# Moving the B0 gather of the S5 input tables from GpSimd to ScalarE, with its transpose and evacuation moved to the K-matmul step

A Trainium2 kernel in raw Bass, reviewed for correctness before it was run.

## The reference

~~~python
import math
import jax, jax.numpy as jnp
from jax import lax
import numpy as np
D_MODEL = 2048
BATCH = 1
SEQ = 1024
DEPTH = 1
DEC_BATCH = 8
DEC_SEQ = 1
PAST_LEN = 256
PAGE_SIZE = 128
SSM_WIDTH = D_MODEL // 2
SSM_GROUP_SIZE = 16
SSM_GROUPS = SSM_WIDTH // SSM_GROUP_SIZE
SSM_STATE = 64
DT_MIN = 1e-3
DT_MAX = 1e-1
SB_HEAD_DIM = 128
SB_WIDTH = D_MODEL // 2
SB_HEADS = SB_WIDTH // SB_HEAD_DIM
SB_SCALE = 1.0 / math.sqrt(SB_HEAD_DIM)
SB_BIAS_LO = -7.0
SB_BIAS_HI = -5.0
Q_BLOCK = 128
RMS_EPS = 1e-6
SPLITS = (SSM_WIDTH, 2 * SSM_WIDTH, 2 * SSM_WIDTH + SB_WIDTH, 2 * SSM_WIDTH + 2 * SB_WIDTH,
          2 * SSM_WIDTH + 3 * SB_WIDTH, 2 * SSM_WIDTH + 4 * SB_WIDTH,
          2 * SSM_WIDTH + 4 * SB_WIDTH + D_MODEL)
N_IN = 2 * SSM_WIDTH + 4 * SB_WIDTH + 2 * D_MODEL
kernel_name = 'hybrid_s5_stickbreaking_gated_step'
def rmsnorm(x, g):
    xf = x.astype(jnp.float32)
    y = xf * lax.rsqrt(jnp.mean(xf * xf, axis=-1, keepdims=True) + RMS_EPS)
    return (y * g.astype(jnp.float32)).astype(x.dtype)
def s5_scan(u, h0, A_re, A_im, log_dt, B_re, B_im, C_re, C_im, D):
    f32 = jnp.float32
    b, L, _ = u.shape
    uf = u.astype(f32).reshape(b, L, SSM_GROUPS, SSM_GROUP_SIZE)
    lam = lax.complex(A_re.astype(f32), A_im.astype(f32))
    dt = jnp.exp(log_dt.astype(f32))[:, None]
    a_bar = jnp.exp(lam * dt)
    b_bar = ((a_bar - 1.0) / lam)[:, :, None] * lax.complex(B_re.astype(f32), B_im.astype(f32))
    bu = jnp.einsum('blgc,gpc->blgp', uf.astype(jnp.complex64), b_bar)
    bu = bu.at[:, 0].add(a_bar[None] * h0)
    a_seq = jnp.broadcast_to(a_bar, bu.shape)
    def combine(left, right):
        a_l, b_l = left
        a_r, b_r = right
        return a_l * a_r, a_r * b_l + b_r
    _, h = lax.associative_scan(combine, (a_seq, bu), axis=1)
    c = lax.complex(C_re.astype(f32), C_im.astype(f32))
    y = jnp.real(jnp.einsum('blgp,gcp->blgc', h, c)) + D.astype(f32).reshape(SSM_GROUPS, SSM_GROUP_SIZE) * uf
    return y.reshape(b, L, SSM_WIDTH), h[:, -1]
def sb_block(q_blk, pos_blk, k, v, k_pos, bias):
    z = jnp.einsum('bqhd,bkhd->bhqk', q_blk.astype(jnp.float32), k) * SB_SCALE + bias[None, :, None, None]
    valid = k_pos[None, :] < pos_blk[:, None]
    log_keep = jnp.where(valid, -jax.nn.softplus(z), 0.0)
    later = lax.cumsum(log_keep, axis=3, reverse=True) - log_keep
    w = jnp.where(valid, jnp.exp(jax.nn.log_sigmoid(z) + later), 0.0)
    return jnp.einsum('bhqk,bkhd->bqhd', w, v)
def sb_sweep(q, k, v, q_pos, k_pos, bias):
    b, lq, h, d = q.shape
    qb = min(Q_BLOCK, lq)
    nb = -(-lq // qb)
    pad = nb * qb - lq
    qp = jnp.pad(q, ((0, 0), (0, pad), (0, 0), (0, 0)))
    pp = jnp.pad(q_pos, (0, pad))
    q_blocks = qp.reshape(b, nb, qb, h, d).transpose(1, 0, 2, 3, 4)
    pos_blocks = pp.reshape(nb, qb)
    kf = k.astype(jnp.float32)
    vf = v.astype(jnp.float32)
    bf = bias.astype(jnp.float32)
    o = lax.map(lambda blk: sb_block(blk[0], blk[1], kf, vf, k_pos, bf), (q_blocks, pos_blocks))
    o = o.transpose(1, 0, 2, 3, 4).reshape(b, nb * qb, h, d)[:, :lq]
    return o.astype(q.dtype)
def mixer_layer(x, h0, past_k, past_v, q_pos, k_pos, p):
    (norm_g, w_in, A_re, A_im, log_dt, B_re, B_im, C_re, C_im, D,
     glu_w, glu_b, sb_bias, w_branch_a, w_branch_b, w_out) = p
    b, L, _ = x.shape
    xn = rmsnorm(x, norm_g)
    proj = xn @ w_in
    u_a, z_a, q, k, v, z_b, g_a, g_b = jnp.split(proj, SPLITS, axis=-1)
    y_a, h_last = s5_scan(u_a, h0, A_re, A_im, log_dt, B_re, B_im, C_re, C_im, D)
    y_a = jax.nn.gelu(y_a, approximate=False)
    y_a = y_a * jax.nn.sigmoid(y_a @ glu_w.astype(jnp.float32) + glu_b.astype(jnp.float32))
    y_a = y_a.astype(x.dtype) * jax.nn.silu(z_a)
    q = q.reshape(b, L, SB_HEADS, SB_HEAD_DIM)
    k = k.reshape(b, L, SB_HEADS, SB_HEAD_DIM)
    v = v.reshape(b, L, SB_HEADS, SB_HEAD_DIM)
    k_all = jnp.concatenate([past_k.astype(k.dtype), k], axis=1)
    v_all = jnp.concatenate([past_v.astype(v.dtype), v], axis=1)
    o = sb_sweep(q, k_all, v_all, q_pos, k_pos, sb_bias).reshape(b, L, SB_WIDTH) * jax.nn.silu(z_b)
    merged = jax.nn.sigmoid(g_a) * (y_a @ w_branch_a) + jax.nn.sigmoid(g_b) * (o @ w_branch_b)
    return x + merged @ w_out, k, v, h_last
def setup_inputs(seed: int = 0) -> dict:
    key = jax.random.key(seed)
    ks = jax.random.split(key, 24)
    f32 = jnp.float32
    n_pages = PAST_LEN // PAGE_SIZE
    n_phys = (DEC_BATCH * n_pages * 5) // 4
    def nrm(k, shape, scale):
        return jax.random.normal(k, shape, f32) * scale
    x_prompt = nrm(ks[0], (BATCH, SEQ, D_MODEL), 1.0)
    x_sample = nrm(ks[1], (DEC_BATCH, DEC_SEQ, D_MODEL), 1.0)
    cache_k = nrm(ks[2], (DEPTH, n_phys, PAGE_SIZE, SB_HEADS, SB_HEAD_DIM), 1.0)
    cache_v = nrm(ks[3], (DEPTH, n_phys, PAGE_SIZE, SB_HEADS, SB_HEAD_DIM), 1.0)
    state_ssm_re = nrm(ks[4], (DEPTH, DEC_BATCH, SSM_GROUPS, SSM_STATE), 0.1)
    state_ssm_im = nrm(ks[5], (DEPTH, DEC_BATCH, SSM_GROUPS, SSM_STATE), 0.1)
    page_table = jax.random.permutation(ks[6], n_phys)[: DEC_BATCH * n_pages].reshape(DEC_BATCH, n_pages).astype(jnp.int32)
    norm_g = 1.0 + nrm(ks[7], (DEPTH, D_MODEL), 0.02)
    w_in = nrm(ks[8], (DEPTH, D_MODEL, N_IN), D_MODEL ** -0.5)
    n = jnp.arange(SSM_STATE, dtype=f32)
    ssm_A_re = -0.5 + nrm(ks[9], (DEPTH, SSM_GROUPS, SSM_STATE), 0.01)
    ssm_A_im = math.pi * n + nrm(ks[10], (DEPTH, SSM_GROUPS, SSM_STATE), 0.01)
    ssm_log_dt = jax.random.uniform(ks[11], (DEPTH, SSM_GROUPS), f32, math.log(DT_MIN), math.log(DT_MAX))
    ssm_B_re = nrm(ks[12], (DEPTH, SSM_GROUPS, SSM_STATE, SSM_GROUP_SIZE), (2 * SSM_GROUP_SIZE) ** -0.5)
    ssm_B_im = nrm(ks[13], (DEPTH, SSM_GROUPS, SSM_STATE, SSM_GROUP_SIZE), (2 * SSM_GROUP_SIZE) ** -0.5)
    ssm_C_re = nrm(ks[14], (DEPTH, SSM_GROUPS, SSM_GROUP_SIZE, SSM_STATE), (2 * SSM_STATE) ** -0.5)
    ssm_C_im = nrm(ks[15], (DEPTH, SSM_GROUPS, SSM_GROUP_SIZE, SSM_STATE), (2 * SSM_STATE) ** -0.5)
    ssm_D = nrm(ks[16], (DEPTH, SSM_WIDTH), 1.0)
    glu_w = nrm(ks[17], (DEPTH, SSM_WIDTH, SSM_WIDTH), SSM_WIDTH ** -0.5)
    glu_b = nrm(ks[18], (DEPTH, SSM_WIDTH), 0.01)
    sb_bias = jax.random.uniform(ks[23], (DEPTH, SB_HEADS), f32, SB_BIAS_LO, SB_BIAS_HI)
    w_branch_a = nrm(ks[19], (DEPTH, SSM_WIDTH, D_MODEL), SSM_WIDTH ** -0.5)
    w_branch_b = nrm(ks[20], (DEPTH, SB_WIDTH, D_MODEL), SB_WIDTH ** -0.5)
    w_out = nrm(ks[21], (DEPTH, D_MODEL, D_MODEL), D_MODEL ** -0.5)
    norm_f = 1.0 + nrm(ks[22], (D_MODEL,), 0.02)
    return {'x_prompt': x_prompt, 'x_sample': x_sample, 'cache_k': cache_k, 'cache_v': cache_v,
            'state_ssm_re': state_ssm_re, 'state_ssm_im': state_ssm_im, 'page_table': page_table,
            'norm_g': norm_g, 'w_in': w_in, 'ssm_A_re': ssm_A_re, 'ssm_A_im': ssm_A_im,
            'ssm_log_dt': ssm_log_dt, 'ssm_B_re': ssm_B_re, 'ssm_B_im': ssm_B_im,
            'ssm_C_re': ssm_C_re, 'ssm_C_im': ssm_C_im, 'ssm_D': ssm_D, 'glu_w': glu_w, 'glu_b': glu_b,
            'sb_bias': sb_bias, 'w_branch_a': w_branch_a, 'w_branch_b': w_branch_b, 'w_out': w_out,
            'norm_f': norm_f}
def reference(x_prompt, x_sample, cache_k, cache_v, state_ssm_re, state_ssm_im, page_table,
              norm_g, w_in, ssm_A_re, ssm_A_im, ssm_log_dt, ssm_B_re, ssm_B_im, ssm_C_re, ssm_C_im,
              ssm_D, glu_w, glu_b, sb_bias, w_branch_a, w_branch_b, w_out, norm_f):
    f32 = jnp.float32
    bp, seq = x_prompt.shape[0], x_prompt.shape[1]
    dec_b, dec_seq = x_sample.shape[0], x_sample.shape[1]
    n_pages = page_table.shape[1]
    past_len = n_pages * cache_k.shape[2]
    q_pos_p = jnp.arange(seq, dtype=jnp.int32)
    k_pos_p = q_pos_p
    q_pos_s = past_len + jnp.arange(dec_seq, dtype=jnp.int32)
    k_pos_s = jnp.arange(past_len + dec_seq, dtype=jnp.int32)
    hp, hs = x_prompt, x_sample
    kp_l, vp_l, ks_l, vs_l = [], [], [], []
    srp_l, sip_l, srs_l, sis_l = [], [], [], []
    for l in range(DEPTH):
        p = (norm_g[l], w_in[l], ssm_A_re[l], ssm_A_im[l], ssm_log_dt[l], ssm_B_re[l], ssm_B_im[l],
             ssm_C_re[l], ssm_C_im[l], ssm_D[l], glu_w[l], glu_b[l], sb_bias[l],
             w_branch_a[l], w_branch_b[l], w_out[l])
        h0_p = jnp.zeros((bp, SSM_GROUPS, SSM_STATE), jnp.complex64)
        empty = jnp.zeros((bp, 0, SB_HEADS, SB_HEAD_DIM), x_prompt.dtype)
        hp, kp, vp, sp = mixer_layer(hp, h0_p, empty, empty, q_pos_p, k_pos_p, p)
        past_k = cache_k[l][page_table].reshape(dec_b, past_len, SB_HEADS, SB_HEAD_DIM)
        past_v = cache_v[l][page_table].reshape(dec_b, past_len, SB_HEADS, SB_HEAD_DIM)
        h0_s = lax.complex(state_ssm_re[l].astype(f32), state_ssm_im[l].astype(f32))
        hs, ks_, vs_, ss = mixer_layer(hs, h0_s, past_k, past_v, q_pos_s, k_pos_s, p)
        kp_l.append(kp)
        vp_l.append(vp)
        ks_l.append(ks_)
        vs_l.append(vs_)
        srp_l.append(jnp.real(sp))
        sip_l.append(jnp.imag(sp))
        srs_l.append(jnp.real(ss))
        sis_l.append(jnp.imag(ss))
    y_prompt = rmsnorm(hp, norm_f)
    y_sample = rmsnorm(hs, norm_f)
    k_prompt = jnp.stack(kp_l, axis=0)
    v_prompt = jnp.stack(vp_l, axis=0)
    k_sample = jnp.stack(ks_l, axis=0)
    v_sample = jnp.stack(vs_l, axis=0)
    ssm_re_prompt = jnp.stack(srp_l, axis=0)
    ssm_im_prompt = jnp.stack(sip_l, axis=0)
    ssm_re_sample = jnp.stack(srs_l, axis=0)
    ssm_im_sample = jnp.stack(sis_l, axis=0)
    return (y_prompt, y_sample, k_prompt, v_prompt, k_sample, v_sample,
            ssm_re_prompt, ssm_im_prompt, ssm_re_sample, ssm_im_sample)
_drawn_inputs = setup_inputs
def setup_inputs(seed=0):
    import zlib
    import numpy as np
    out = dict(_drawn_inputs(seed))
    spreads = {}
    factors = {'norm_g': 2.775,
     'ssm_A_re': 16.585,
     'ssm_C_re': 8.0,
     'ssm_C_im': 7.305,
     'glu_b': 25.039,
     'sb_bias': 4.656,
     'norm_f': 7.849,
     'cache_k': 8.0,
     'cache_v': 8.0}
    for name, (base, spread) in spreads.items():
        noise = np.random.default_rng([zlib.crc32(name.encode()), seed]).standard_normal(out[name].shape)
        drawn = base * np.exp(spread * noise) if base else spread * noise
        out[name] = __import__('jax').numpy.asarray(drawn.astype(out[name].dtype))
    for name, factor in factors.items():
        out[name] = (out[name] * factor).astype(out[name].dtype)
    return out
~~~

## The kernel before

This version passed the check below.

Parts that the change does not touch are left out, as marked.

~~~python
import math
import numpy as np
import concourse.bass as bass
from concourse import mybir
F32 = mybir.dt.float32
F32R = mybir.dt.float32r
I32 = mybir.dt.int32
ALU = mybir.AluOpType
ACT = mybir.ActivationFunctionType
AX = mybir.AxisListType
P = 128
D_MODEL, SEQ, NEW = 2048, 1024, 8
TOK = SEQ + NEW
WIDTH = D_MODEL // 2
HEADS, HEAD = 8, 128
GROUPS, GC, STATE = 64, 16, 64
N_PAGES, PAGE = 2, 128
KT = D_MODEL // P
CK = 8
FT = WIDTH // P
NB = 3
NC = TOK // NB
CH = 8
NCH = SEQ // CH
HG = 4
EPS = 1e-6
SCALE = 1.0 / math.sqrt(HEAD)
NEG = -1e30
WORK = 10656
POOL_HALF = 62
B1, B2 = 5, 3
EARLY = B2 * P
LATE = (TOK - EARLY) // 2
DVE_A = 176
PRIMED = 1
TILES = 10
CHUNKS = 2 * TILES
PTS = 8 * TILES
U, Q, K, V, ZB, ZA, GB0, GB1, GA0, GA1 = range(TILES)
def weight_column(tile, i):
    at = {U: 0, ZA: 1, Q: 2, K: 3, V: 4, ZB: 5}
    if tile in at:
        return at[tile] * WIDTH + i * P
    base = 6 * WIDTH + (D_MODEL if tile in (GB0, GB1) else 0)
    return base + i * 2 * P + (P if tile in (GA1, GB1) else 0)
class Carve:
    def __init__(self, buf):
        self.buf, self.at = buf, 0
    def take(self, cols, parts=P):
        a = self.buf[0:parts, self.at:self.at + cols]
        self.at += cols
        assert self.at <= WORK, self.at
        return a
class Chain:
    def __init__(self, eng, sem, base=0):
        self.eng, self.sem, self.base, self.n = eng, sem, base, 0
# ... lines 57 to 61 left out
def build(stack, nc, x_prompt, x_sample, cache_k, cache_v, st_re, st_im, page_table, norm_g, w_in, A_re, A_im, log_dt,
          B_re, B_im, C_re, C_im, Dw, glu_w, glu_b, sb_bias, w_a, w_b, w_out, norm_f,
          y_prompt, y_sample, k_prompt, v_prompt, k_sample, v_sample, re_prompt, im_prompt, re_sample, im_sample):
    def sb(name, shape, dt=F32):
        return nc.alloc_sbuf_tensor(name, shape, dt)
    def sem(name):
        return nc.alloc_semaphore(name)
    def dram(name, shape):
        return nc.dram_tensor(name, shape, F32, kind="Internal").ap()
    x_at = (nc.sbuf_base + 31) // 32 * 32
    XH = sb("x_high", [P, KT, TOK], F32R)
    xl_at = (nc.sbuf_base + 31) // 32 * 32
    XL = sb("x_low", [P, KT, TOK], F32R)
# ... lines 75 to 84 left out
    work = sb("work", [P, WORK])
    ident = sb("ident", [P, P])
    cmask = sb("causal_mask", [P, P])
    tab = sb("s5_tables", [P, 7, GROUPS])
# ... lines 89 to 102 left out
    us_diag = sb("u_new_diagonal", [P, 2, HG * NEW])
    B0 = sb("first_inputs", [P, P])[:, :]
    pages = sb("pages", [1, NEW * N_PAGES], I32)
    acc = [nc.alloc_psum_tensor(f"acc{s}", [P, NB, 512], F32) for s in range(2)]
    side = nc.alloc_psum_tensor("side", [P, 2, 512], F32)
# ... lines 108 to 116 left out
    XB = 5
# ... lines 118 to 125 left out
    TS = 20
# ... lines 127 to 132 left out
    T = [tp[:, 64 * n:64 * n + 64] for n in range(17)] + [tab[:, n, :] for n in range(7)] + [tp[:, 64 * n:64 * n + 64] for n in range(17, TS)]
    X_BANKS = [(n % 2, n // 2 % 3) for n in range(KT)] + [((0, 2), (1, 2), (1, 0), (0, 1), (1, 1))[n % 5] for n in range(KT)]
# ... lines 135 to 146 left out
    m_flat = c.take(1024)
    M1 = m_flat[:, 0:512].rearrange("p (g q) -> p g q", g=HG)
    M2 = m_flat[:, 512:1024].rearrange("p (g q) -> p g q", g=HG)
    Kt = m_flat[0:GC, 0:HG * 15 * GC].rearrange("p (g q) -> p g q", g=HG)
    T1, T2 = m_flat[:, 0:512], m_flat[:, 512:1024]
    N1 = c.take(HG * 9 * GC).rearrange("p (g q) -> p g q", g=HG)
    N2 = c.take(HG * 9 * GC).rearrange("p (g q) -> p g q", g=HG)
    Er = c.take(512).rearrange("p (g j) -> p g j", g=HG)
    Ei = c.take(512).rearrange("p (g j) -> p g j", g=HG)
# ... lines 156 to 162 left out
    PT = [v_flat[:, 256 * n:256 * n + 256] for n in range(4)]
    SO = c.take(P, HG * NEW)
    Bc, Bm = c.take(HG * GC), c.take(HG * GC)
    BcX, BmX = Bc.rearrange("p (g c) -> p g c", g=HG), Bm.rearrange("p (g c) -> p g c", g=HG)
    h12 = c.take(2 * HG * NEW).rearrange("p (f g b) -> p f g b", f=2, g=HG)
# ... lines 168 to 171 left out
    fo = c.take(P, HG)
    B0T = c.take(P)
    c.at = WORK - (12 * HG + 6 * HG + NEW)
    pw = c.take(12 * HG)
    turn = c.take(6 * HG).rearrange("p (a g) -> p a g", a=6)
    u_new = c.take(NEW)
    TT = [work[:, turn_at + 256 * n:turn_at + 256 * n + 256] for n in range(4)]
# ... lines 179 to 188 left out
    M = [c.take(TOK) for _ in range(FT)]
# ... lines 190 to 201 left out
    SLOT, USE = (0, 1, 2, 3, 0, 1, 2, 0), (1, 1, 1, 1, 2, 2, 2, 3)
    SLOT_AT = (0, 2 * WIDTH, 4 * WIDTH, FT * TOK)
# ... lines 204 to 211 left out
    h2 = over_xh[:, :, EARLY:EARLY + B2 * P].rearrange("p f (b n) -> p f b n", b=B2)
    h8 = over_xl[0:NEW, :, EARLY + P:EARLY + 2 * P]
    nf, junk = over_xl[:, :, EARLY:EARLY + P], over_xl[:, :, EARLY + P:EARLY + 2 * P]
    fresh = EARLY + B2 * P
    split_xl = nc.alloc_sbuf_tensor_at("split_over_x_low", [P, KT, TOK], F32R, offset=xl_at)
    raw4 = [r[:, :, :] for r in raw] + [over_xh[:, CK * n:CK * n + CK, fresh:fresh + P] for n in range(2)]
    hi4 = [b[:, :, :] for b in hi] + [split_xl[:, CK * n:CK * n + CK, fresh:fresh + P] for n in range(2)]
    lo4 = [b[:, :, :] for b in lo] + [split_xl[:, CK * n:CK * n + CK, fresh - P:fresh] for n in range(2)]
    hi4f = [b[:, :, :].bitcast(F32) for b in hi] + [b.bitcast(F32) for b in hi4[2:4]]
    raw_loaded = [sem("raw_loaded0"), sem("raw_loaded1")]
    hi_ready, lo_ready, chunk_used = sem("hi_ready"), sem("lo_ready"), sem("chunk_used")
    stage_ready = [sem("stage_ready0"), sem("stage_ready1")]
    stage_sent = [sem("stage_sent0"), sem("stage_sent1")]
    den_ready, consts_in = sem("den_ready"), sem("consts_in")
    act_chain, pool_consts, br_a, br_b, h_rstd = [sem(s) for s in
        ("act_chain", "pool_consts", "branch_a_used", "branch_b_used", "h_rstd")]
    g_in_rows, xs_in = sem("norm_g_rows_in"), sem("x_new_in")
    pre_mm, xs_sq, xs_hi = sem("prologue_mm"), sem("x_new_squares"), sem("x_new_high")
    gcol_ready = sem("norm_g_col_ready")
    squared, var_ready, std_ready, x_scaled_v, x_tr, x_hi, x_lo = [sem(s) for s in
        ("squares", "variance", "std", "x_scaled_v", "x_transposed", "x_hi", "x_lo")]
    dve_chain, pool_chain = sem("dve_chain"), sem("pool_chain")
    dt_in, par_in, par_mm = sem("log_dt_in"), sem("param_in"), sem("param_transposed")
    u_ready = sem("u_ready")
    s5_in, seed_in, seed_ready, s_seed_ready, seed_out, m_ready, n_ready, n_in, ha_ready = [sem(s) for s in
        ("s5_in", "seed_in", "seed_ready", "state_seed_ready", "seed_out", "s5_m_ready", "s5_n_ready", "s5_n_in", "s5_ha_ready")]
    b_mm, bt_ready, k_mm, kt_ready, kt_pad, toep_in = [sem(s) for s in
        ("s5_b_mm", "s5_bt_ready", "s5_k_mm", "s5_kt_ready", "s5_kt_pad", "s5_toep_in")]
    u_sent, ug_in, yj_sent, yj_in, pq_mm, v_ready, y_mm, yj_ready, fin_ready, p_copied, t_ready, swap_in = [sem(s) for s in
        ("s5_u_sent", "s5_ug_in", "s5_yj_sent", "s5_yj_in", "s5_pq_mm", "s5_v_ready", "s5_y_mm",
         "s5_yj_ready", "s5_fin_ready", "s5_p_copied", "s5_scanned", "s5_swapped_in")]
    hn_ready, ys_mm, ys_ready, yt_mm, yt_ready, y_sent, st_sent = [sem(s) for s in
        ("s5_hn_ready", "s5_ys_mm", "s5_ys_ready", "s5_yt_mm", "s5_yt_ready", "s5_y_sent", "s5_state_sent")]
    at_in, v_tr, vtok_ready, k_tr, ktok_ready, new_tr, new_ready, kv_sent = [sem(s) for s in
        ("attn_in", "v_tr", "vtok_ready", "k_tr", "ktok_ready", "new_tr", "new_ready", "kv_sent")]
    sc_mm, z_ready, lr_ready, l_ready, arg_ready, w_ready, w_tr, wt_ready, pv_mm, oz_ready, oz_sent, szb_ready = [sem(s) for s in
        ("score_mm", "z_ready", "lr_ready", "log_ready", "arg_ready", "w_ready", "w_tr", "wt_ready", "pv_mm", "oz_ready",
         "oz_sent", "szb_ready")]
    xa_ready, xb_ready = sem("act_hi_ready"), sem("act_lo_ready")
    tile_in = [sem(f"tile_in{t}") for t in range(FT)]
    y_gelu = sem("y_gelu")
    sz_in, y2_ready = [sem("sz_in0"), sem("sz_in1")], sem("y2_ready")
    pg_in, pg_k, pg_v, q_in = sem("pages_in"), [sem("page_k0"), sem("page_k1")], [sem("page_v0"), sem("page_v1")], [sem("q_in0"), sem("q_in1")]
    zs_part, zs_tr, sarg_ready, sl_ready, sw_ready, sw_tr, swt_ready, spv_mm, ozs_ready = [sem(s) for s in
        ("zs_part", "zs_tr", "sarg_ready", "slog_ready", "sw_ready", "sw_tr", "swt_ready",
         "spv_mm", "ozs_ready")]
    g_in = [sem("gates_in0"), sem("gates_in1")]
    m_in_s = [sem("products_in0"), sem("products_in1")]
    ga_sent = [sem("products_sent0"), sem("products_sent1")]
    o_used = sem("o_slots_used")
    nf_in, h_norm, y_out, new_res = [sem(s) for s in ("norm_f_in", "h_norm", "y_out", "new_residual")]
    x_res = [sem(f"x_res{q}") for q in range(4)]
    raw_more = [sem("raw_loaded2"), sem("raw_loaded3")]
# ... lines 265 to 272 left out
    BRB = BR0 + KT
    OUT0 = BR0 + 2 * KT
    HI_M = 3 * FT + 1
    STORE = (12, 14, 16, 18, 20)
# ... lines 277 to 285 left out
    STAGED = (Q, K, V, ZA, GB0, GB1, GA0, GA1)
# ... lines 287 to 294 left out
    def _(sp):
# ... lines 296 to 344 left out
        def phase_a(i, last):
# ... lines 346 to 384 left out
            def s5_seeds(hf):
                g0 = i * (2 * HG) + hf * HG
                for dst, src in ((N1, t_n[0]), (N2, t_n[1])):
                    sp.dma_start(dst[:, :, 0:GC], src[:, bass.ds(g0 * GC, HG * GC)].rearrange("p (g c) -> p g c", g=HG)).then_inc(n_in, 16)
            def u_groups():
                sp.wait_ge(u_ready, i + 1)
                sp.dma_start(t_u, uT).then_inc(u_sent, 16)
                sp.dma_start(t_us, u_new).then_inc(u_sent, 16)
                sp.wait_ge(u_sent, (i + 1) * 32)
                rows = t_u.rearrange("(g c) (t j) -> t c g j", c=GC, t=CH)
                for tau in range(CH):
                    sp.dma_start(Ug[tau * GC:(tau + 1) * GC], rows[CH - 1 - tau][:, :, 0:NCH]).then_inc(ug_in, 16)
                us_rows = t_us.rearrange("(f g c) b -> g c f b", f=2, g=HG)
                for g in range(HG):
                    sp.dma_start(us_diag[g * 2 * GC:g * 2 * GC + GC, :, g * NEW:(g + 1) * NEW], us_rows[g]).then_inc(ug_in, 16)
            def y_rows(hf):
                sp.wait_ge(yj_ready, i * 2 + hf + 1)
                rows = t_yj.rearrange("(g c) (t j) -> t c g j", c=GC, t=CH)
                for t in range(CH):
                    sp.dma_start(rows[t][:, hf * HG:(hf + 1) * HG],
                                 xy[t * GC:(t + 1) * GC, hf * 512:(hf + 1) * 512].rearrange("p (g j) -> p g j", g=HG)).then_inc(yj_sent, 16)
            def y_back():
                sp.wait_ge(yj_sent, (i + 1) * 256)
                sp.dma_start(yT, t_yj).then_inc(yj_in, 16)
            def toeplitz(hf):
                sp.wait_ge(kt_ready, i * 2 + hf + 1)
                sp.wait_ge(kt_pad, i * 2 + hf + 1)
                for tau in range(CH):
                    sp.dma_start(Toep[tau * GC:(tau + 1) * GC], Kt[:, :, tau * GC:(tau + CH) * GC]).then_inc(toep_in, 16)
            def swap(ready, count, dst, src):
                sp.wait_ge(ready, count)
# ... lines 416 to 676 left out
    TURN, BT, KM, PQ, SCAN, ROT, YM, YS = (4, 20), (8, 24), (11, 27), (13, 30), (15, 32), (17, 34), (18, 36), (19, 37)
    YN, YT = 38, 40
    VT, NTR, KTR, ZB_AT = 45, 46, 57, 44
    SC = (47, 49, 53, 56, 60, 64, 68, 72)
    ST = (48, 51, 55, 59, 63, 67, 71, 75)
    WT = (51, 54, 58, 62, 66, 70, 74, 78)
    PV = tuple(p + 1 for p in WT)
    EXP = (48, 51, 55, 59, 63, 67, 72, 75)
    Y_AT = (74, 75, 75, 76, 76, 77, 79, 79)
    @block.scalar
    def _(act):
# ... lines 688 to 762 left out
                nc.scalar.activation(tok3(stage[s][:, :]), acc_v(t % 2), ACT.Silu if t == ZA else ACT.Sigmoid).then_inc(stage_ready[s], 1)
        def split_hi(b, loaded, used):
            act.wait_ge(raw_loaded[b], loaded)
            act.wait_ge(chunk_used, used + PRIMED)
            nc.scalar.copy(hi[b][:, :, :], raw[b][:, :, :]).then_inc(hi_ready, 1)
        def y_high(t):
            act.wait_ge(tile_in[t], 32)
            nc.scalar.copy(XH[:, t, :], f32(XL[:, t, :])).then_inc(xa_ready, 1)
        def phase_a(i, last):
            for p in range(PTS):
                if p % 4 == 0:
                    cn = p // 4 + 1
                    split_hi(cn % 2, i * (CHUNKS * 8) + 16 * (cn // 2) + 16, i * CHUNKS + cn - 1)
                if p % 8 == 0 and 0 < p < 72 and p // 8 - 1 != ZB:
                    evacuate(i, p // 8 - 1)
                if p == (76 if last else 72):
                    evacuate(i, GA0, last)
                if last:
                    for t in range(1, FT):
                        if p == Y_AT[t]:
                            y_high(t)
                if p == ZB_AT:
                    evacuate(i, ZB)
                for hf in range(2):
                    if p == BT[hf]:
                        act.wait_ge(b_mm, 2 * i + hf + 1)
                        nc.scalar.copy(B0T, side[:, 1, 0:P])
                        nc.scalar.copy(B1T, side[:, 0, :].rearrange("p (g s) -> p g s", g=HG)).then_inc(bt_ready, 1)
                    if p == KM[hf]:
                        act.wait_ge(k_mm, 2 * i + hf + 1)
                        nc.scalar.copy(Kt[:, :, 7 * GC:15 * GC], side[0:GC, 0, :].rearrange("p (g q) -> p g q", g=HG)).then_inc(kt_ready, 1)
                    if p == YM[hf]:
                        act.wait_ge(y_mm, 2 * i + hf + 1)
                        act.wait_ge(st_sent, i * 320 + 160 * hf + PRIMED)
                        nc.scalar.copy(fo, side[0:HG, 1, 0:P]).then_inc(fin_ready, 1)
                        nc.scalar.copy(xy[:, hf * 512:(hf + 1) * 512], side[:, 0, :]).then_inc(yj_ready, 1)
                    if p == YS[hf]:
                        act.wait_ge(ys_mm, 2 * i + hf + 1)
                        if hf == 1:
                            act.wait_ge(st_sent, i * 320 + 160 + PRIMED)
                        nc.scalar.copy(ysT[:, hf * 64:(hf + 1) * 64], side[0:NEW, 1, 0:64])
                        nc.scalar.copy(SO, side[0:HG * NEW, 0, 0:P]).then_inc(ys_ready, 1)
                if p == YT + 1:
                    act.wait_ge(yt_ready, 2 * i + 2)
                    nc.scalar.activation(xy, xy, ACT.Gelu).then_inc(y_gelu, 1)
                if p == VT:
                    act.wait_ge(v_tr, i + 1)
                    nc.scalar.copy(vtok, side_flat).then_inc(vtok_ready, 1)
                if p == NTR:
                    act.wait_ge(new_tr, i + 1)
                    nc.scalar.copy(smp, side[0:NEW, 0, 0:3 * P]).then_inc(new_ready, 1)
                for qb in range(8):
                    w = P * (qb + 1)
                    if p == EXP[qb]:
                        act.wait_ge(arg_ready, 8 * i + qb + 1 + PRIMED)
                        nc.scalar.activation(zb[qb % 2][:, 0:w], zb[qb % 2][:, 0:w], ACT.Exp).then_inc(w_ready, 1)
                    if p == WT[qb]:
                        act.wait_ge(w_tr, 8 * i + qb + 1)
# ... lines 821 to 849 left out
        def weigh_second_page(b):
            act.wait_ge((pg_v + [pg_v2, pg_v3])[SLOT[b]], 32 * USE[b])
            for hd in range(HEADS):
                page = values[SLOT[b]][:, WIDTH + hd * HEAD:WIDTH + (hd + 1) * HEAD]
                w = 64 + b * HEADS + hd
                last_op = nc.scalar.mul(page, page, Zs[:, w:w + 1])
            last_op.then_inc(v_weighed, 1)
        def values_high(b):
            act.wait_ge(v_sum, b + 1)
# ... lines 859 to 967 left out
        nc.scalar.mul(h[:, 2, :].rearrange("p (f n) -> p f n", f=KT), h2[:, :, 2, :], rstd_2[:, 2:3]).then_inc(h_last, 1)
    @block.gpsimd
    def _(pool):
        nc.gpsimd.memset(zero1[:, :], 0.0).then_inc(pool_chain, 1)
        nc.gpsimd.memset(ident[:, :], 0.0).then_inc(pool_chain, 1)
        nc.gpsimd.memset(cmask[:, :], 0.0).then_inc(pool_chain, 1)
        nc.gpsimd.memset(us_diag[:, :, :], 0.0)
        nc.gpsimd.memset(ones, 1.0)
        pool.wait_ge(pool_chain, 3)
        nc.gpsimd.affine_select(out=ident[:, :], in_=ident[:, :], compare_op=ALU.not_equal, fill=1.0, base=0,
                                pattern=[[-1, P]], channel_multiplier=1)
        nc.gpsimd.affine_select(out=cmask[:, :], in_=cmask[:, :], compare_op=ALU.is_gt, fill=NEG, base=0,
                                pattern=[[-1, P]], channel_multiplier=1).then_inc(pool_consts, 1)
        G = nc.gpsimd
# ... lines 982 to 1060 left out
        PER = 2 * POOL_HALF
        with pool.Fori(0, FT) as i:
            for hf in range(2):
                step = Chain(pool, pool_chain, i * PER + (table_steps + hf * POOL_HALF))
                pool.wait_ge(s5_in, i * 192 + 96 * (hf + 1))
                if hf == 0:
                    pool.wait_ge(oz_ready, 8 * i + PRIMED)
                else:
                    pool.wait_ge(y_mm, 2 * i + 1)
                pwv = pw.rearrange("p (a g) -> p a g", a=12)
                step(nc.gpsimd.tensor_copy(pwv[:, 0:7, :], tab[:, :, bass.ds(i * (2 * HG) + hf * HG, HG)]))
                step(nc.gpsimd.tensor_tensor(Bm[64:128, :], zero1[64:128, :].broadcast_to([64, HG * GC]), Bm[64:128, :], ALU.subtract))
                def wide(a, n):
                    return pwv[:, a, :].unsqueeze(2).broadcast_to([P, HG, n])
                def cmul(o1, o2, x1, x2, cr, ci, n, sign, done=None):
                    t = [q[:, 0:HG * n].rearrange("p (g n) -> p g n", g=HG) for q in PT]
                    step(nc.gpsimd.tensor_tensor(t[0], x1, wide(cr, n), ALU.mult),
                         nc.gpsimd.tensor_tensor(t[1], x2, wide(ci, n), ALU.mult),
                         nc.gpsimd.tensor_tensor(t[2], x2, wide(cr, n), ALU.mult),
                         nc.gpsimd.tensor_tensor(t[3], x1, wide(ci, n), ALU.mult))
                    first, second = (ALU.subtract, ALU.add) if sign > 0 else (ALU.add, ALU.subtract)
                    if done is None:
                        step(nc.gpsimd.tensor_tensor(o1, t[0], t[1], first),
                             nc.gpsimd.tensor_tensor(o2, t[2], t[3], second))
                    else:
                        step(nc.gpsimd.tensor_tensor(o1, t[0], t[1], first))
                        nc.gpsimd.tensor_tensor(o2, t[2], t[3], second).then_inc(done, 1)
                        pool.wait_ge(done, 2 * i + hf + 1)
                def square(cr, ci, dr, di):
                    a, b = pwv[:, cr, :], pwv[:, ci, :]
                    step(nc.gpsimd.tensor_tensor(pwv[:, 7, :], a, a, ALU.mult),
                         nc.gpsimd.tensor_tensor(pwv[:, 8, :], b, b, ALU.mult),
                         nc.gpsimd.tensor_tensor(pwv[:, 9, :], a, b, ALU.mult),
                         nc.gpsimd.tensor_copy(B0.rearrange("p (g c) -> p g c", g=HG), M1[:, :, 0:2 * GC]))
                    step(nc.gpsimd.tensor_tensor(pwv[:, dr, :], pwv[:, 7, :], pwv[:, 8, :], ALU.subtract),
                         nc.gpsimd.tensor_tensor(pwv[:, di, :], pwv[:, 9, :], pwv[:, 9, :], ALU.add))
                doubled = ((1, 0, 1), (2, 4, 5), (4, 10, 11))
                cmul(M1[:, :, 0:GC], M2[:, :, 0:GC], BcX, BmX, 2, 3, GC, 1)
                for n, cr, ci in doubled:
                    w = n * GC
                    cmul(M1[:, :, w:2 * w], M2[:, :, w:2 * w], M1[:, :, 0:w], M2[:, :, 0:w], cr, ci, w, 1,
                         m_ready if n == 4 else None)
                    if n == 1:
                        square(0, 1, 4, 5)
                    if n == 2:
                        square(4, 5, 10, 11)
                pool.wait_ge(n_in, i * 64 + 32 * (hf + 1))
                for n, cr, ci in doubled:
                    w = n * GC
                    cmul(N1[:, :, w:2 * w], N2[:, :, w:2 * w], N1[:, :, 0:w], N2[:, :, 0:w], cr, ci, w, -1)
                cmul(N1[:, :, 8 * GC:9 * GC], N2[:, :, 8 * GC:9 * GC], N1[:, :, 4 * GC:5 * GC], N2[:, :, 4 * GC:5 * GC], 10, 11, GC, -1,
                     n_ready)
                if hf == 1:
                    pool.wait_ge(hn_ready, 2 * i + 1)
                tA = [q[:, 0:HG * NEW].rearrange("p (g b) -> p g b", g=HG) for q in PT]
                step(nc.gpsimd.tensor_tensor(tA[0], h12[:, 0], wide(0, NEW), ALU.mult),
                     nc.gpsimd.tensor_tensor(tA[1], h12[:, 1], wide(1, NEW), ALU.mult))
                nc.gpsimd.tensor_tensor(hA, tA[0], tA[1], ALU.subtract).then_inc(ha_ready, 1)
                pool.wait_ge(ha_ready, 2 * i + hf + 1)
                assert step.n == POOL_HALF, step.n
    @block.vector
    def _(dve):
        V = nc.vector
# ... lines 1124 to 1247 left out
        def phase_a(i, last):
            ch = Chain(dve, dve_chain, i * DVE_A + base)
            for p in range(PTS):
# ... lines 1251 to 1257 left out
                for hf in range(2):
# ... lines 1259 to 1266 left out
                    if p == KM[hf]:
                        dve.wait_ge(k_mm, 2 * i + hf + 1)
                        V.memset(Kt[:, :, 0:7 * GC], 0.0).then_inc(kt_pad, 1)
                    if p == PQ[hf]:
                        dve.wait_ge(pq_mm, 2 * i + hf + 1)
# ... lines 1272 to 1276 left out
                    if p == SCAN[hf]:
# ... lines 1278 to 1280 left out
                        for g in range(HG):
                            last_op = V.tensor_tensor_scan(T2[:, g * NCH:(g + 1) * NCH],
                                                        turn[:, 2, g:g + 1].broadcast_to([P, NCH]),
                                                        T1[:, g * NCH:(g + 1) * NCH], 0.0, ALU.mult, ALU.add)
                        last_op.then_inc(t_ready, 1)
                        dve.wait_ge(t_ready, 2 * i + hf + 1)
                        V.memset(V1[:, :, 0:1], 0.0)
# ... lines 1288 to 1369 left out
        for n in range(KT):
# ... lines 1371 to 1398 left out
            if n == KT - 1:
                dve.wait_ge(zs_tr, 2)
                last_op = V.tensor_tensor(ozs.rearrange("p (h b) -> p h b", h=HEADS),
                                          side[:, 0, 0:HEADS * NEW].rearrange("p (h b) -> p h b", h=HEADS), szb_s[:, :, :], ALU.mult)
                last_op.then_inc(ozs_ready, 1)
                dve.wait_ge(xa_ready, 3 * FT + 1)
                V.tensor_tensor(XL[:, 0:HEADS, SEQ:TOK], ozs.rearrange("p (t b) -> p t b", b=NEW), f32(XH[:, 0:HEADS, SEQ:TOK]), ALU.subtract).then_inc(xb_ready, 1)
# ... lines 1406 to 1530 left out
    def _(pe):
        mm, tr = nc.tensor.matmul, nc.tensor.transpose
        for s in (chunk_used, o_tr[0], o_tr[1]):
            pe.sem_inc(s, PRIMED)
# ... lines 1535 to 1537 left out
        pe.wait_ge(g_in_rows, 16)
        tr(side[:, 1, 0:KT], grow, ident[0:KT, 0:KT]).then_inc(pre_mm, 1)
        pe.wait_ge(xs_in, 16)
        tr(acc[1][:, 2, 0:P], xs, ident[:, :]).then_inc(pre_mm, 1)
        pe.wait_ge(xs_sq, 1)
        one(side[:, 0, 0:P], ones, ssq).then_inc(pre_mm, 1)
        pe.wait_ge(par_in, 32)
        pe.wait_ge(gcol_ready, 1)
        for n in range(2):
            a_, o = A_rows[:, 64 * n:64 * n + 64], P + 64 * n
            one(side[0:64, 1, o:o + 64], a_, ident[0:64, 0:64])
            last = one(side[64:128, 1, o:o + 64], a_, ident[0:64, 0:64])
        last.then_inc(par_mm, 1)
        def x_transposes(n):
# ... lines 1552 to 1555 left out
            for b in range(4):
                if k == 0:
                    pe.wait_ge(x_scaled_v, 4 * half + b + 1)
                last = tr(x_bank(n)[:, b * P:(b + 1) * P], x_block(4 * half + b)[:, k, :], ident[:, :])
            last.then_inc(x_tr, 1)
        ALL = [(a, a * NC, NC) for a in range(NB)]
# ... lines 1562 to 1569 left out
        def first_tile():
# ... lines 1571 to 1574 left out
            for k in range(FT):
                last = tr(side_flat[:, k * P:(k + 1) * P], C_rows[:, k, :], ident[:, :])
            last.then_inc(par_mm, 1)
            for k in range(4):
                last = tr(acc[0][:, 0, k * P:(k + 1) * P], S_rows[:, k, :], ident[:, :])
            last.then_inc(par_mm, 1)
            for n in range(KT + 3, KT + 6):
# ... lines 1582 to 1585 left out
            for k in range(CK):
                last_op = products(0, k, k, 0, ALL[0:1], k == 0, False)
                x_transposes(KT + 6 + k)
            for n in range(KT + 6 + CK, 2 * KT):
                x_transposes(n)
            pe.wait_ge(x_lo, 2 * KT)
            for k in range(CK):
                last_op = products(0, k, k, 0, ALL[1:], k == 0, False)
            last_op.then_inc(chunk_used, 1)
            split_ready(2)
            for k in range(CK):
                last_op = products(1, k, CK + k, 0, ALL, False, k == CK - 1)
            last_op.then_inc(chunk_used, 1)
        def acc_free(i, t):
            if t in (0, 1):
# ... lines 1601 to 1605 left out
            elif t - 2 == ZB:
                pe.wait_ge(szb_ready, i + 1)
            else:
                s, m = stage_of(t - 2)
                pe.wait_ge(stage_ready[s], i * 4 + m + 1 + PRIMED)
        def phase_a(i, last, steps):
            for p in steps:
                cn = p // 4
                t, half = chunk_of(cn, last)
                if p % 4 == 0:
                    if half == 0:
                        acc_free(i, t)
                    split_ready(i * CHUNKS + cn + 1)
                for kk in (2 * (p % 4), 2 * (p % 4) + 1):
                    k = half * CK + kk
                    last_op = products(cn % 2, kk, k, t % 2, ALL, k == 0, k == KT - 1)
                if p % 4 == 3:
                    last_op.then_inc(chunk_used, 1)
                for hf in range(2):
                    if p == BT[hf]:
                        pe.wait_ge(m_ready, 2 * i + hf + 1)
                        if hf == 0:
                            pe.wait_ge(oz_ready, 8 * i + PRIMED)
                        else:
                            pe.wait_ge(ys_ready, 2 * i + 1)
                        for g in range(HG):
                            tr(side[:, 0, g * P:(g + 1) * P], M1[:, g, :], ident[:, :])
                        tr(side[:, 1, 0:P], B0, ident[:, :]).then_inc(b_mm, 1)
                    if p == KM[hf]:
                        pe.wait_ge(n_ready, 2 * i + hf + 1)
                        pe.wait_ge(bt_ready, 2 * i + hf + 1)
                        for g in range(HG):
                            last_op = one(side[:, 0, g * P:(g + 1) * P], M1[:, g, :], N1[:, g, 0:CH * GC])
                        last_op.then_inc(k_mm, 1)
                    if p == PQ[hf]:
                        pe.wait_ge(kt_ready, 2 * i + hf + 1)
                        if hf == 0:
                            pe.wait_ge(ug_in, i * 192 + 192)
                        for g in range(HG):
                            last_op = one(side[:, 0, g * P:(g + 1) * P], B1T[:, g, :], Ug[:, HG * hf + g, :])
                        last_op.then_inc(pq_mm, 1)
                    if p == YM[hf]:
                        pe.wait_ge(v_ready, 2 * i + hf + 1)
                        pe.wait_ge(toep_in, (i * 2 + (hf + 1)) * (16 * CH))
                        for g in range(HG):
                            out = side[:, 0, g * P:(g + 1) * P]
                            mm(out, Toep[:, g, :], Ug[:, HG * hf + g, :], start=True, stop=False)
                            mm(out, N1[:, g, GC:9 * GC], V1[:, g, 0:NCH], start=False, stop=True)
                        tr(side[0:HG, 1, 0:P], V1[:, :, NCH], ident[:, :])
                        one(side[:, 1, 256:256 + HG * NEW], B0T, us_diag[:, hf, :]).then_inc(y_mm, 1)
                    if p == YS[hf]:
                        pe.wait_ge(hn_ready, 2 * i + hf + 1)
                        pe.wait_ge(yj_ready, 2 * i + hf + 1)
                        for g in range(HG):
                            one(side[0:NEW, 1, g * GC:(g + 1) * GC], hn[:, g, :], N1[:, g, 0:GC])
                        tr(side[0:HG * NEW, 0, 0:P], hn_flat, ident[:, :]).then_inc(ys_mm, 1)
                if p == YN:
                    pe.wait_ge(ys_ready, 2 * i + 2)
                    one(side[:, 0, 0:NEW], ysT, ident[0:NEW, 0:NEW]).then_inc(yt_mm, 1)
                if p == VT:
                    pe.wait_ge(at_in, i * 48 + 48 + PRIMED)
                    pe.wait_ge(yt_ready, 2 * i + 2)
                    for kb in range(8):
                        last_op = tr(side_flat[:, kb * P:(kb + 1) * P], vT[:, kb * P:(kb + 1) * P], ident[:, :])
                    last_op.then_inc(v_tr, 1)
                if p == KTR:
                    pe.wait_ge(z_ready, 8 * i + 4)
                    for kb in range(8):
                        last_op = tr(side_flat[:, kb * P:(kb + 1) * P], kT[:, kb * P:(kb + 1) * P], ident[:, :])
                    last_op.then_inc(k_tr, 1)
                if p == NTR:
                    pe.wait_ge(vtok_ready, i + 1)
                    for n, src in enumerate((qT, kT, vT)):
                        last_op = tr(side[0:NEW, 0, n * P:(n + 1) * P], src[:, SEQ:TOK], ident[:, :])
                    last_op.then_inc(new_tr, 1)
                for qb in range(8):
                    if p == WT[qb]:
# ... lines 1683 to 1689 left out
                        for kb in range(qb + 1):
                            last_op = tr(side_flat[:, kb * P:(kb + 1) * P], zb[qb % 2][:, kb * P:(kb + 1) * P], ident[:, :])
                        last_op.then_inc(w_tr, 1)
                    if p == PV[qb]:
                        pe.wait_ge(wt_ready, 8 * i + qb + 1)
                        for kb in range(qb + 1):
                            last_op = mm(side[:, 0, 0:P], vtok[:, kb * P:(kb + 1) * P], wT[:, kb * P:(kb + 1) * P], start=kb == 0, stop=kb == qb)
                        last_op.then_inc(pv_mm, 1)
                for qb in range(8):
                    w = P * (qb + 1)
                    if p == SC[qb]:
# ... lines 1701 to 1706 left out
                        for a in range(0, w, 512):
                            e = min(a + 512, w)
                            last_op = one(side_flat[:, a:e], qT[:, qb * P:(qb + 1) * P], kT[:, a:e])
                        last_op.then_inc(sc_mm, 1)
        first_tile()
        for i in range(FT):
# ... lines 1713 to 1725 left out
        def decode_scores():
            pe.wait_ge(zs_part, NEW)
            for n in range(N_PAGES):
                last = tr(side[0:64, 0, n * P:(n + 1) * P], Zs[:, n * 64:(n + 1) * 64], ident[:, :])
            last.then_inc(zs_tr, 1)
        def decode_weights():
            pe.wait_ge(sw_ready, 1)
            for n in range(N_PAGES):
                last = tr(side[:, 0, n * 64:(n + 1) * 64], s_z[:, n * P:(n + 1) * P], ident[0:64, 0:64])
            last.then_inc(sw_tr, 1)
        def decode_values(b):
# ... lines 1737 to 1743 left out
        def decode_rows():
            pe.wait_ge(swt_ready, 2)
            for hd in range(HEADS):
                last = tr(side[:, 0, hd * NEW:(hd + 1) * NEW], rows_o[:, hd * HEAD:(hd + 1) * HEAD], ident[0:NEW, 0:NEW])
            last.then_inc(zs_tr, 1)
        for n in range(KT):
# ... lines 1750 to 1793 left out
        def turn(half, j, s):
            pe.wait_ge(o_ready[s], j + (8 * half + 1) + PRIMED)
            pe.wait_ge(o_added[s], j + 8 * half + PRIMED)
            for blk in range(B2 if half else 4):
                last = tr(side[:, s, blk * P:(blk + 1) * P], stage[s][:, blk * P:(blk + 1) * P], ident[:, :])
            if half == 0:
                last = tr(acc[s][:, 2, 0:P], stage[s][:, 4 * P:5 * P], ident[:, :])
            last.then_inc(o_tr[s], 1)
        HALF_COLS = ([(0, EARLY, LATE), (1, EARLY + LATE, LATE)], [(0, 0, EARLY)])
# ... lines 1803 to 1831 left out
        for f in range(KT):
            last = tr(acc[f // 8][0:NEW, 1 + f // 4 % 2, f % 4 * P:(f % 4 + 1) * P], outs_new[:, f, :], ident[:, :])
        last.then_inc(osm_tr, 1)
        with pe.Fori(4, last_pair) as j:
            out_pair(1, j, (1, j, 4))
        out_pair(1, last_pair, None)
_INS = ["x_prompt", "x_sample", "cache_k", "cache_v", "state_ssm_re", "state_ssm_im", "page_table", "norm_g", "w_in",
        "ssm_A_re", "ssm_A_im", "ssm_log_dt", "ssm_B_re", "ssm_B_im", "ssm_C_re", "ssm_C_im", "ssm_D", "glu_w", "glu_b",
        "sb_bias", "w_branch_a", "w_branch_b", "w_out", "norm_f"]
_OUTS = [(1, SEQ, D_MODEL), (NEW, 1, D_MODEL), (1, 1, SEQ, HEADS, HEAD), (1, 1, SEQ, HEADS, HEAD),
         (1, NEW, 1, HEADS, HEAD), (1, NEW, 1, HEADS, HEAD), (1, 1, GROUPS, STATE), (1, 1, GROUPS, STATE),
         (1, NEW, GROUPS, STATE), (1, NEW, GROUPS, STATE)]
def kernel(**inputs):
# ... lines 1845 to 1849 left out
    for name in _INS:
        a = np.ascontiguousarray(inputs[name])
        arrays[f"in_{name}"] = a
        args.append(nc.dram_tensor(f"in_{name}", a.shape, mybir.dt.from_np(a.dtype), kind="ExternalInput").ap())
    for n, shape in enumerate(_OUTS):
        args.append(nc.dram_tensor(f"out_{n}", shape, F32, kind="ExternalOutput").ap())
# ... lines 1856 to 1860 left out
~~~

## The change

The GpSimd chain that builds the S5 tables copied the first 32 columns of each group of M1 into B0 twice per half, once in each `square`. The change takes that copy off GpSimd and lets ScalarE do it once, after the M1 transposes are finished. TensorE then transposes B0 behind the K matmuls, and ScalarE evacuates the result to B0T before the YM step reads it. Three new semaphores carry the handoffs, and POOL_HALF falls to 60 to match the shorter chain.

~~~diff
--- before.py
+++ after.py
@@ -26,9 +26,9 @@
 EPS = 1e-6
 SCALE = 1.0 / math.sqrt(HEAD)
 NEG = -1e30
 WORK = 10656
-POOL_HALF = 62
+POOL_HALF = 60
 B1, B2 = 5, 3
 EARLY = B2 * P
 LATE = (TOK - EARLY) // 2
 DVE_A = 176
@@ -234,8 +234,9 @@
     dt_in, par_in, par_mm = sem("log_dt_in"), sem("param_in"), sem("param_transposed")
     u_ready = sem("u_ready")
     s5_in, seed_in, seed_ready, s_seed_ready, seed_out, m_ready, n_ready, n_in, ha_ready = [sem(s) for s in
         ("s5_in", "seed_in", "seed_ready", "state_seed_ready", "seed_out", "s5_m_ready", "s5_n_ready", "s5_n_in", "s5_ha_ready")]
+    b0_ready, b0_mm, b0t_ready = sem("s5_b0_ready"), sem("s5_b0_mm"), sem("s5_b0t_ready")
     b_mm, bt_ready, k_mm, kt_ready, kt_pad, toep_in = [sem(s) for s in
         ("s5_b_mm", "s5_bt_ready", "s5_k_mm", "s5_kt_ready", "s5_kt_pad", "s5_toep_in")]
     u_sent, ug_in, yj_sent, yj_in, pq_mm, v_ready, y_mm, yj_ready, fin_ready, p_copied, t_ready, swap_in = [sem(s) for s in
         ("s5_u_sent", "s5_ug_in", "s5_yj_sent", "s5_yj_in", "s5_pq_mm", "s5_v_ready", "s5_y_mm",
@@ -785,13 +786,15 @@
                     evacuate(i, ZB)
                 for hf in range(2):
                     if p == BT[hf]:
                         act.wait_ge(b_mm, 2 * i + hf + 1)
-                        nc.scalar.copy(B0T, side[:, 1, 0:P])
                         nc.scalar.copy(B1T, side[:, 0, :].rearrange("p (g s) -> p g s", g=HG)).then_inc(bt_ready, 1)
+                        nc.scalar.copy(B0.rearrange("p (g c) -> p g c", g=HG), M1[:, :, 0:2 * GC]).then_inc(b0_ready, 1)
                     if p == KM[hf]:
                         act.wait_ge(k_mm, 2 * i + hf + 1)
                         nc.scalar.copy(Kt[:, :, 7 * GC:15 * GC], side[0:GC, 0, :].rearrange("p (g q) -> p g q", g=HG)).then_inc(kt_ready, 1)
+                        act.wait_ge(b0_mm, 2 * i + hf + 1)
+                        nc.scalar.copy(B0T, side[:, 1, 0:P]).then_inc(b0t_ready, 1)
                     if p == YM[hf]:
                         act.wait_ge(y_mm, 2 * i + hf + 1)
                         act.wait_ge(st_sent, i * 320 + 160 * hf + PRIMED)
                         nc.scalar.copy(fo, side[0:HG, 1, 0:P]).then_inc(fin_ready, 1)
@@ -1089,10 +1092,9 @@
                 def square(cr, ci, dr, di):
                     a, b = pwv[:, cr, :], pwv[:, ci, :]
                     step(nc.gpsimd.tensor_tensor(pwv[:, 7, :], a, a, ALU.mult),
                          nc.gpsimd.tensor_tensor(pwv[:, 8, :], b, b, ALU.mult),
-                         nc.gpsimd.tensor_tensor(pwv[:, 9, :], a, b, ALU.mult),
-                         nc.gpsimd.tensor_copy(B0.rearrange("p (g c) -> p g c", g=HG), M1[:, :, 0:2 * GC]))
+                         nc.gpsimd.tensor_tensor(pwv[:, 9, :], a, b, ALU.mult))
                     step(nc.gpsimd.tensor_tensor(pwv[:, dr, :], pwv[:, 7, :], pwv[:, 8, :], ALU.subtract),
                          nc.gpsimd.tensor_tensor(pwv[:, di, :], pwv[:, 9, :], pwv[:, 9, :], ALU.add))
                 doubled = ((1, 0, 1), (2, 4, 5), (4, 10, 11))
                 cmul(M1[:, :, 0:GC], M2[:, :, 0:GC], BcX, BmX, 2, 3, GC, 1)
@@ -1628,16 +1630,18 @@
                             pe.wait_ge(oz_ready, 8 * i + PRIMED)
                         else:
                             pe.wait_ge(ys_ready, 2 * i + 1)
                         for g in range(HG):
-                            tr(side[:, 0, g * P:(g + 1) * P], M1[:, g, :], ident[:, :])
-                        tr(side[:, 1, 0:P], B0, ident[:, :]).then_inc(b_mm, 1)
+                            last_op = tr(side[:, 0, g * P:(g + 1) * P], M1[:, g, :], ident[:, :])
+                        last_op.then_inc(b_mm, 1)
                     if p == KM[hf]:
                         pe.wait_ge(n_ready, 2 * i + hf + 1)
                         pe.wait_ge(bt_ready, 2 * i + hf + 1)
                         for g in range(HG):
                             last_op = one(side[:, 0, g * P:(g + 1) * P], M1[:, g, :], N1[:, g, 0:CH * GC])
                         last_op.then_inc(k_mm, 1)
+                        pe.wait_ge(b0_ready, 2 * i + hf + 1)
+                        tr(side[:, 1, 0:P], B0, ident[:, :]).then_inc(b0_mm, 1)
                     if p == PQ[hf]:
                         pe.wait_ge(kt_ready, 2 * i + hf + 1)
                         if hf == 0:
                             pe.wait_ge(ug_in, i * 192 + 192)
@@ -1645,8 +1649,9 @@
                             last_op = one(side[:, 0, g * P:(g + 1) * P], B1T[:, g, :], Ug[:, HG * hf + g, :])
                         last_op.then_inc(pq_mm, 1)
                     if p == YM[hf]:
                         pe.wait_ge(v_ready, 2 * i + hf + 1)
+                        pe.wait_ge(b0t_ready, 2 * i + hf + 1)
                         pe.wait_ge(toep_in, (i * 2 + (hf + 1)) * (16 * CH))
                         for g in range(HG):
                             out = side[:, 0, g * P:(g + 1) * P]
                             mm(out, Toep[:, g, :], Ug[:, HG * hf + g, :], start=True, stop=False)
~~~

## The check

The check is the build for the chip, then a run in the instruction-level simulator with its race detector on. The run must end, and the outputs must be finite and agree with the reference within bounds. The ways it can end:

A. it passes
B. a data race: two accesses to the same memory (SBUF, PSUM or DRAM) that nothing orders, a PSUM bank conflict among them
C. a semaphore race: a wait that different increments can meet, or an increment or clear that is not ordered with a wait and can change what the wait sees
D. deadlock or hang: instructions wait on each other for ever, whether the build finds the cycle, the simulator stops, or the run times out
E. NaN or inf turns up in an output or on the way
F. wrong values: finite, but they differ from the reference by more than the check allows
G. a read of memory that was never written or still holds another tile's data, or an access out of bounds
H. the build refuses the kernel: no space, an operand or instruction that the hardware rules do not allow, or a check of the builder such as low-precision accumulation
I. the chip stops the program with an error

## The review, before the run

**Pool count.** Each `step` counts its operations. The old half was 2 + 6 + (6+6+5) + 12 for two squares + 18 + 5 + 2 = 62. Each square loses one operation, so the half is 60. `POOL_HALF = 60` agrees, the assert holds, and `PER` follows.

**M1 into B0, write before read.** ScalarE waits on `b_mm`. TensorE raises it after `m_ready`, and Pool raises that only after waiting for the last M1 write. Columns 0:32 of each group are final by then. Safe.

**B0.** ScalarE writes it and raises `b0_ready`; TensorE waits on that before the transpose. ScalarE waits on `b0_mm` at KM before the next half's BT can rewrite B0. Safe.

**PSUM side bank 1.** The B0 transpose still follows the `oz_ready`/`ys_ready` wait made at BT on the same engine. ScalarE reads bank 1 after `b0_mm`. TensorE's PQ writes go to bank 0. The YM writes into bank 1 now wait for `b0t_ready`. The PSUM page's rule against two engines in one bank and quadrant is kept.

**B0T.** It is written after `b0_mm`, and YM reads it after `b0t_ready`. The next write needs the next half's `b0_mm`, which TensorE issues after its YM read. Safe.

**Counts and deadlock.** Each new semaphore rises once per half and is awaited at `2 * i + hf + 1`. BT on ScalarE feeds KM on TensorE, which feeds KM on ScalarE, then YM on TensorE. There is no cycle.

**M1, read before overwrite.** This deserves the least trust. M1 and Kt share `m_flat`:
- M1 group g starts at column 128g. The B0 copy reads columns 0–31, 128–159, 256–287 and 384–415 on all partitions.
- `Kt = m_flat[0:GC, 0:HG * 15 * GC]` has a group pitch of 240 on partitions 0–15. VectorE's `V.memset(Kt[:, :, 0:7 * GC], 0.0)` writes columns 0–111, 240–351, 480–591 and 720–831.
- The two overlap on partitions 0–15 in columns 0–31 and 256–287.

The memset waits only for `k_mm`. TensorE raises `k_mm` after `n_ready` and `bt_ready`. ScalarE attaches `bt_ready` to the B1T copy, which it issues **before** the B0 copy. So `bt_ready` says nothing about the B0 read. The wait that would cover it, `pe.wait_ge(b0_ready, 2 * i + hf + 1)`, stands after `last_op.then_inc(k_mm, 1)`. `k_mm` can therefore release VectorE while ScalarE is still reading M1.

No indirect edge rescues half 0. BT is p = 8 and KM is p = 11, and ScalarE's `split_hi` at p = 8 comes before the B0 copy. The next `split_hi` is at p = 12, after KM.

Half 1 has no such edge. BT is p = 24 and KM is p = 27. At p = 24 both `split_hi` and `evacuate` come before the BT block, and the next `split_hi` is at p = 28. No ScalarE signal between the B0 copy and the memset can reach VectorE or TensorE, apart from `b0_ready`, which is awaited too late.

ScalarE's own Kt write is in order behind the B0 copy. The later T1 writes come through `kt_ready` and `pq_mm`, which are also after it. Only the VectorE memset is exposed.

In the old code Pool had finished reading M1 before `m_ready`, so `k_mm` was sufficient. With several TensorE steps between BT and KM, the copy probably finishes first in simulated time and the values stay right. The race detector needs an ordering edge, and none exists. Raising `bt_ready` on the B0 copy, or waiting for `b0_ready` before the K matmuls, would close it.

**Numerics.** These are the same fp32 copies and transposes, with no new source of NaN. Shapes agree: 4 × 32 = 128 columns.

Chances: A 13%, B 78%, C 3%, D 2%, E 1%, F 1%, G 1%, H 1%, I 0%.
Forecast: B

## The result

The version failed with a data race.

~~~text
RaceCondition: Single-core race (core 0)
WRITE(work) without proper synchronization with prior op READ(work) which is Activation instruction #60, but this WRITE is only synchronized with Activation instructions through #59.
Prior Instruction I-1835 : ACT TensorCopy out=[dt.float32@first_inputs_set:[[128, 128], [1, 128]]] in=[dt.float32@work_set+3088:[[10656, 128], [128, 4], [1, 32]]]  update:S[s5_b0_ready]++1
Current Instruction I-3817 : DVE Memset wait:S[s5_k_mm]>=R[DVE_tmp_3814] out=[dt.float32@work_set+3088:[[10656, 16], [240, 4], [1, 112]]] mode=Const constant=0  update:S[s5_kt_pad]++1
~~~

## The repair

A later version passed the same check. Against the failing version:

~~~diff
--- before.py
+++ after.py
@@ -785,18 +785,19 @@
                 if p == ZB_AT:
                     evacuate(i, ZB)
                 for hf in range(2):
                     if p == BT[hf]:
                         act.wait_ge(b_mm, 2 * i + hf + 1)
                         nc.scalar.copy(B1T, side[:, 0, :].rearrange("p (g s) -> p g s", g=HG)).then_inc(bt_ready, 1)
                         nc.scalar.copy(B0.rearrange("p (g c) -> p g c", g=HG), M1[:, :, 0:2 * GC]).then_inc(b0_ready, 1)
                     if p == KM[hf]:
                         act.wait_ge(k_mm, 2 * i + hf + 1)
+                        act.wait_ge(b0_ready, 2 * i + hf + 1)
                         nc.scalar.copy(Kt[:, :, 7 * GC:15 * GC], side[0:GC, 0, :].rearrange("p (g q) -> p g q", g=HG)).then_inc(kt_ready, 1)
                         act.wait_ge(b0_mm, 2 * i + hf + 1)
                         nc.scalar.copy(B0T, side[:, 1, 0:P]).then_inc(b0t_ready, 1)
                     if p == YM[hf]:
                         act.wait_ge(y_mm, 2 * i + hf + 1)
                         act.wait_ge(st_sent, i * 320 + 160 * hf + PRIMED)
                         nc.scalar.copy(fo, side[0:HG, 1, 0:P]).then_inc(fin_ready, 1)
                         nc.scalar.copy(xy[:, hf * 512:(hf + 1) * 512], side[:, 0, :]).then_inc(yj_ready, 1)
                     if p == YS[hf]:
@@ -1262,18 +1263,19 @@
                         dve.wait_ge(m_ready, 1)
                         dve.wait_ge(s5_in, i * 192 + 96)
                         if hf == 1:
                             dve.wait_ge(y_mm, 2 * i + 1)
                         turning(i, hf, ch, range(5))
                     if p == TURN[hf] + 4:
                         turning(i, hf, ch, range(5, 7))
                     if p == KM[hf]:
                         dve.wait_ge(k_mm, 2 * i + hf + 1)
+                        dve.wait_ge(b0_ready, 2 * i + hf + 1)
                         V.memset(Kt[:, :, 0:7 * GC], 0.0).then_inc(kt_pad, 1)
                     if p == PQ[hf]:
                         dve.wait_ge(pq_mm, 2 * i + hf + 1)
                         dve.wait_ge(ha_ready, 2 * i + hf + 1)
                         dve.wait_ge(toep_in, (i * 2 + (hf + 1)) * (16 * CH))
                         e_r = Er.rearrange("p g j -> p (g j)")
                         V.tensor_copy(T2, side[:, 0, :]).then_inc(p_copied, 1)
                         ch(V.tensor_tensor(T1, side[:, 0, :], e_r, ALU.mult))
                     if p == SCAN[hf]:
~~~

## Which parts matter

Each of these was run through the same check:

- only the part of the repair at lines 794 to 794 (from `nc.scalar.copy(Kt[:, :, 7 * GC:15 * GC], side[0:GC, 0, :].rearrange("p`) of the failing version: failed with a data race, as before
- only the part of the repair at lines 1271 to 1271 (from `V.memset(Kt[:, :, 0:7 * GC], 0.0).then_inc(kt_pad, 1)`) of the failing version: failed with a data race, as before

## Why

**The shared bytes.** M1 and Kt are two views of one buffer, `m_flat`. The tool text gives both accesses the same start, `work_set+3088`.

- The B0 copy reads `[[10656, 128], [128, 4], [1, 32]]`: columns 0–31, 128–159, 256–287 and 384–415 on all 128 partitions.
- The memset writes `[[10656, 16], [240, 4], [1, 112]]`: columns 0–111, 240–351, 480–591 and 720–831 on partitions 0–15.

They meet on partitions 0–15 in columns 0–31 and 256–287.

**The missing edge.** At BT, ScalarE issues the B1T copy with `.then_inc(bt_ready, 1)`, and then the B0 copy with `.then_inc(b0_ready, 1)`. At KM, TensorE waits for `n_ready` and `bt_ready`, runs the K matmuls and raises `k_mm`. Only after `last_op.then_inc(k_mm, 1)` does it reach `pe.wait_ge(b0_ready, 2 * i + hf + 1)`.

VectorE's memset waits on `k_mm` alone. What `k_mm` brings it from ScalarE therefore ends at the B1T copy. The report says the same: the read is Activation instruction #60, and the memset "is only synchronized with Activation instructions through #59". The B1T copy stands directly before the B0 copy, which fits #59.

Before the change GpSimd read M1 for B0 and finished before `m_ready`. TensorE waited for `m_ready` before the M1 transposes, so `k_mm` covered that read. Moving the read to ScalarE, behind `bt_ready`, took it out of that cover.

**The second writer.** ScalarE's own Kt copy at KM writes `Kt[:, :, 7 * GC:15 * GC]`: columns 112–239, 352–479, 592–719 and 832–959 on partitions 0–15. These meet the B0 read in columns 128–159 and 384–415. The copy waits on `k_mm`, which does not cover the B0 read either. In the code shown, only program order on ScalarE stands between the two.

**The repair.** It adds `wait_ge(b0_ready, 2 * i + hf + 1)` before each Kt writer. `b0_ready` is raised by the B0 copy itself, once per half, so each wait proves that this half's read has ended. This cures the fault: an edge from the B0 read of M1 to each write now exists.

The runs of parts decide that both lines are needed:

- With only the ScalarE wait the race stays, as the arithmetic predicts, because the memset is still open.
- With only the VectorE wait a data race stays too. The uncovered write shown in the code is ScalarE's Kt copy, so the detector apparently did not accept ScalarE's program order as sufficient here. The message of that run is not printed, so the pair is an inference from the column overlap.

The rest of the change has no part in this report: `POOL_HALF = 60`, the moved B0 transpose, `b0_mm` and the YM wait on `b0t_ready`. The repair leaves them as they were.

**Another repair.** Placing `pe.wait_ge(b0_ready, ...)` before the K matmuls would put the B0 read in front of `k_mm` and so cover both writers with one moved line. Not run.

**Not settled.** The report does not name the half or trip in words; its #60 has to be counted out on ScalarE, whose earlier code is partly left out. Half 0 had no indirect edge through the `split_hi` at p = 8, which comes before the B0 copy.

## On a chip

Harm is possible but not shown: a memset landing before the B0 read would put zeros into B0 on partitions 0–15, and B0T and the YM matmul on `us_diag` would carry them on. Nothing printed shows whether ScalarE's own Kt copy could overtake that read on a chip. The Trainium skill's page "Trainium Architecture — The Big Picture" calls unsynchronised access by two engines to one memory a real hazard. Several TensorE steps lie between BT and KM in the code, so the copy would probably be done in time, but no run on a chip is shown.

## The review in hindsight

The review was right. The deciding step was setting the column ranges of M1 and Kt side by side and noting that `bt_ready` sits on the copy issued before the B0 copy, so `k_mm` "can therefore release VectorE while ScalarE is still reading M1". The report names that same pair.

One step was wrong, by the inference above: "ScalarE's own Kt write is in order behind the B0 copy", followed by "Only the VectorE memset is exposed." It took program order on one engine as enough, and did not compute the columns of that second write. `Kt[:, :, 7 * GC:15 * GC]` covers 112–239 and 352–479, which meet the read in 128–159 and 384–415. The run with the VectorE wait alone still failed with a data race. By the code, both fixes that the review proposed would put the B0 read before `k_mm` and so would cover this write as well; neither was run.

Half 0 had no rescue through the `split_hi` at p = 8, which comes before the B0 copy.

## What to carry to other kernels

When a read moves to another engine or to a later place, list every later writer of those bytes under all names of the buffer, and check that each writer's wait is downstream of the moved read's own increment, or of one on a later compute instruction or drain of the reading engine, or, for a writer on the reading engine itself, that an explicit drain stands between the two. An increment on the instruction before the read says nothing about the read. Include writers on the reader's own engine: here a wait on the other engine's writer alone still left a data race.
